# A change to a kernel

A Trainium2 kernel in raw Bass. Each change is traced through the code before it is run; then its result is given, and at the end why.

## The inputs

From the reference program:

~~~python
D_MODEL = 1024
BATCH = 1
SEQ = 256
DEPTH = 2
DEC_BATCH = 8
DEC_SEQ = 8
PAST_LEN = 2048
PAGE_SIZE = 128
PLE_DIM = 256
W_POOL = 512
POOL_WINDOWS = (2, 4, 8, 16)
N_POOL_GROUPS = 4
POOL_GROUP = W_POOL // N_POOL_GROUPS
POOL_BUF = max(POOL_WINDOWS) - 1
W_SCONV = 512
SCONV_K = 3
W_CCONV = 512
CCONV_K = 31
D_FF = 2816
N_BRANCH = 3
IN_COLS = W_POOL + 3 * W_SCONV + 2 * W_CCONV + N_BRANCH * D_MODEL
EPS = 1e-6
kernel_name = "hybrid_pool_shortconv_conformer_decoder_step"
~~~

The reference program's inputs, by name, type and shape:

~~~text
x_prompt: float32 [1, 256, 1024]
x_sample: float32 [8, 8, 1024]
p_prompt: float32 [2, 1, 256, 256]
p_sample: float32 [2, 8, 8, 256]
state_pool: float32 [2, 8, 15, 512]
state_sconv: float32 [2, 8, 2, 512]
state_cconv: float32 [2, 8, 30, 512]
g_f1_pre: float32 [2, 1024]
w_f1_gate: float32 [2, 1024, 2816]
w_f1_up: float32 [2, 1024, 2816]
w_f1_down: float32 [2, 2816, 1024]
g_f1_post: float32 [2, 1024]
g_mix_pre: float32 [2, 1024]
w_in: float32 [2, 1024, 6144]
pool_w: float32 [2, 4, 128, 128]
pool_scale: float32 [2, 512]
w_pool_out: float32 [2, 512, 1024]
sc_conv: float32 [2, 3, 512]
w_sc_out: float32 [2, 512, 1024]
cf_conv: float32 [2, 31, 512]
cf_conv_b: float32 [2, 512]
cf_ln_g: float32 [2, 512]
cf_ln_b: float32 [2, 512]
w_cf_out: float32 [2, 512, 1024]
w_o: float32 [2, 1024, 1024]
g_mix_post: float32 [2, 1024]
g_f2_pre: float32 [2, 1024]
w_f2_gate: float32 [2, 1024, 2816]
w_f2_up: float32 [2, 1024, 2816]
w_f2_down: float32 [2, 2816, 1024]
g_f2_post: float32 [2, 1024]
g_ple_pre: float32 [2, 1024]
w_ple_gate: float32 [2, 1024, 1024]
w_ple_proj: float32 [2, 256, 1024]
g_ple_post: float32 [2, 1024]
g_final: float32 [1024]
~~~

## The kernel

This version passes the check below. Parts that the changes do not touch are left out, as marked.

~~~python
from contextlib import ExitStack
import concourse.bass as bass
from concourse import mybir
F32 = mybir.dt.float32
F32R = mybir.dt.float32r
ALU = mybir.AluOpType
ACT = mybir.ActivationFunctionType
P = 128
DEPTH = 2
D = 1024
DFF = 2816
W = 512
PLE = 256
SEQ, NSEQ, SLEN = 256, 8, 8
T = SEQ + NSEQ * SLEN
TPAD = 384
DT, FT, WT, PT = D // P, DFF // P, W // P, PLE // P
# ... lines 18 to 22 left out
PHASES = [("f1_up", FT // 2, DT), ("f1_dn", DT // 2, FT // 2),
# ... lines 24 to 27 left out
          ("pg", 2, DT)]
# ... lines 29 to 34 left out
_MOVED = [("f1_up", 4 * PAIRS["f1_up"]), ("glu", 8), ("short", 8), ("pool", 4), ("bgate", 4),
          ("gate0", 8), ("out0", 8), ("gate1", 6), ("poolw", 4), ("gate1b", 2), ("out1", 8),
          ("gate2", 8), ("out2", 8), ("f2_up", 4 * PAIRS["f2_up"]), ("pg", 8)]
MOVED0 = {n: sum(k for _, k in _MOVED[:i]) for i, (n, _) in enumerate(_MOVED)}
NMOVED = sum(k for _, k in _MOVED)
_SQ = [("post1", DT), ("pre1", DT), ("ln", WT), ("post2", DT), ("pre2", DT),
       ("post3", DT), ("pre3", DT), ("post4", DT), ("pre4", DT)]
# ... lines 42 to 49 left out
SIG0 = {"f1": 0, "glu": FT, "gate0": FT + WT, "gate1": FT + WT + DT, "gate2": FT + WT + 2 * DT,
        "f2": FT + WT + 3 * DT, "pg": 2 * FT + WT + 3 * DT}
# ... lines 52 to 70 left out
def trunk(nc, x, par, side, early, w_proj, g_rows, streams, y, states):
    with ExitStack() as ctx:
        def sb(name, cols, dt=F32, where=ctx):
            return where.enter_context(nc.sbuf_tensor(name, [P, *cols], dt))
# ... lines 75 to 89 left out
        ssq = sb("ssq", [TPAD])
# ... lines 91 to 94 left out
        ones = ones_r[:, :].bitcast(F32)
# ... lines 96 to 112 left out
        bg = sb("bg", [WT, T])
# ... lines 114 to 120 left out
        gate = sb("gate", [DT, T])
        ps = ctx.enter_context(nc.psum_tensor("ps", [P, 8, 512], F32))
        STATB = 7
        bc = ps[:, STATB, 64:64 + T]
# ... lines 125 to 130 left out
        mixer_raw = gate[:, :, :].rearrange("p k t -> p (k t)")[:, 0:MIXER_W]
# ... lines 132 to 136 left out
        early_raw = bg[:, :, :].rearrange("p k t -> p (k t)")[:, 0:EARLY_W]
        proj_raw = gate[:, :, :].rearrange("p k t -> p (k t)")[:, EARLY * T:EARLY * T + PROJ]
        second_raw = [t[:, :, :].rearrange("p k t -> p (k t)")[:, 0:2 * HALF["f1_up"]].rearrange("p (h n) -> p h n", h=2)
                      for t in (gate, f)]
# ... lines 141 to 161 left out
        squared = sem("squared")
        f_out = sem("f_out")
        summed = sem("summed")
# ... lines 165 to 242 left out
        SPREAD = ("post1", "post2", "post3", "pre3", "post4")
        WIDE = (None, "pre1", "ln", "pre2")
        PIECE = [slice(c * 2 * P, (c + 1) * 2 * P) for c in range(4)]
# ... lines 246 to 250 left out
        def v_sq(L, name, m):
            return L * NSQ + (m + 1 if name is None else DT + SQ0[name] + m + 1)
# ... lines 253 to 286 left out
        CHASE_SQ = [bg[:, i, :] for i in range(WT)] + [cc[:, i, :] for i in range(WT)]
        cbuf_flat = cbuf[:, :, :].rearrange("p k w -> p (k w)")
        abuf_flat = abuf[:, :, :].rearrange("p k w -> p (k w)")
        HT = [cbuf_flat[:, i * CW:(i + 1) * CW] for i in range(4)] + [abuf_flat[:, 0:CW]]
        HT_ORDER, HT_BANK = (0, 1, 4, 2, 3), {0: 1, 1: 2, 4: 4, 2: 5, 3: 6}
        QT_BANK = (4, 5, 0, 1, 6)
        G_ROW = [hist[:, (2 if c is None else c) * CW:(3 if c is None else c + 1) * CW] for _, c in CHUNKS]
        HG = [bg[:, :, :].rearrange("p k t -> p (k t)")[:, 0:CW], cc[:, :, :].rearrange("p k t -> p (k t)")[:, 0:CW]]
        SQ_OUT = win[:, :, :].rearrange("p k w -> p (k w)")[:, 0:CW]
        SQ_OUT_DVE = cc[:, :, :].rearrange("p k t -> p (k t)")[:, CW:2 * CW]
        LAST = DEPTH - 1
        acc, fold = pmf[:, 0:len(CHUNKS)], meanw
        sbuf_flat = sbuf[:, :, :].rearrange("p k w -> p (k w)")
        H_TAIL, Q_TAIL = [sbuf_flat[:, n * CW:(n + 1) * CW].rearrange("p (m a t) -> p m a t", m=4, a=2) for n in range(2)]
        LAST_SQ = bg[:, :, :].rearrange("p k t -> p (k t)")[:, CW:CW + TPAD]
        def tokens_of(t, tail, m, chunk):
            b, c = CHUNKS[chunk]
            if c is None:
                return tail[:, m, :, :].rearrange("p a t -> p (a t)")
            return t[:, 4 * c + m, b * P:(b + 1) * P]
        POOL_X = (0, 2, 4, 6)
        win_flat = win[:, :, :].rearrange("p k w -> p (k w)")
# ... lines 309 to 314 stand in the diff
            def load_x(c, k0, k1):
                cols = slice(DT + k0 * T if k0 else 0, DT + k1 * T)
                sp.dma_start(h_all[:, cols], x[:, cols]).then_inc(x_in[c], 16)
            def load_first(c, half, n):
                src = streams["f1_up"][half // 2, :, :].rearrange("p (h n) -> p h n", h=2)
                at = half % 2
                sp.dma_start(raw[:, half:half + n, PIECE[c]], src[:, at:at + n, PIECE[c]]).then_inc(first_raw_in[c, half], 16)
            def load_second(s):
                src = streams["f1_up"][2 + s, :, :].rearrange("p (h n) -> p h n", h=2)
                sp.dma_start(second_raw[s], src).then_inc(second_in[s], 16)
            def load_pair(L, ph, pair):
                src = streams[ph]
                for s in range(2):
                    sp.wait_ge(w_lo, L * NHALF + 4 * (PAIR0[ph] + pair) + 2 * s + 2)
                    row = (L * PAIRS[ph] + pair) * 2 + s
                    sp.dma_start(raw[:, 2 * s:2 * s + 2, 0:HALF[ph]],
                                 src[bass.ds(row, 1), :, :].rearrange("a p (h n) -> (a p) h n", h=2)
                                 ).then_inc(raw_in[s], 16)
            load_x(0, 0, 1)
            load_first(0, 0, 1)
# ... lines 335 to 342 left out
            sp.dma_start(pars[:, 0:FIRST_G], par[:, 0:FIRST_G]).then_inc(pars_in, 16)
            sp.dma_start(pars[:, COUNTS:NPAR], par[:, COUNTS:NPAR]).then_inc(pars_in, 16)
# ... lines 345 to 358 left out
                    if ph == "wo":
                        sp.wait_ge(moved, v_moved(L, "out1", DT - 1))
                        sp.dma_start(early_raw, w_proj[bass.ds(L, 1), :, MIXER_W:MIXER_W + EARLY_W].rearrange("a p n -> (a p) n")).then_inc(early_proj_in, 16)
                    if ph == "f2_dn":
                        sp.wait_ge(moved, v_moved(L, "out2", DT - 1))
                        sp.dma_start(proj_raw, w_proj[bass.ds(L, 1), :, MIXER_W + EARLY_W:].rearrange("a p n -> (a p) n")).then_inc(proj_in, 16)
                        sp.wait_ge(kept_back, L + 1)
                    if n > 2:
                        with sp.Fori(0 if ph != "f1_up" else 1 if L else 2, n) as i:
                            load_pair(L, ph, i)
                    else:
                        for i in range(n):
                            load_pair(L, ph, i)
                if L + 1 < DEPTH:
                    load_pair(L + 1, "f1_up", 0)
            sp.wait_ge(stored, 16 * (DEPTH + 1))
            sp.dma_start(hist[:, 0:3 * CW], g_rows).then_inc(rows_in, 16)
            for n, i in enumerate((2, 3, 4)):
                sp.wait_ge(y_dve, n + 1)
                sp.dma_start(y[:, i * CW:(i + 1) * CW], HT[i]).then_inc(stored, 16)
# ... lines 379 to 385 stand in the diff
                pe.matmul(out, whi, rhs_hi, start=start, stop=False, skip_group_check=True)
                pe.matmul(out, whi, rhs_lo, start=False, stop=False, skip_group_check=True)
                return pe.matmul(out, wlo, rhs_hi, start=False, stop=stop, skip_group_check=True)
            def wait_half(L, ph, pair, j):
                pe.wait_ge(w_lo, v_half(L, ph, pair, j) + 4)
            def pair_of_x(L, ph, pair, moved0, between={}, stat=None, banks_free=False, xl=None, inside={}):
                for j in range(4):
                    wait_half(L, ph, pair, j)
                    if j < 3 and banks_free:
                        pass
                    else:
                        pe.wait_ge(moved, moved0 + j - 4)
                    for k in range(DT):
                        if xl is not None and j == 0:
                            pe.wait_ge(x_ready, xl + k + 1)
                        if (j, k) in inside:
                            inside[j, k](L, stat)
                        mm = products(ps[:, j, 0:T], j, k * P, x_hi[:, k, :], x_lo[:, k, :], k == 0, k == DT - 1)
                    mm.then_inc(halves_done, 1)
                    if j in between:
                        between[j](L, stat)
            def first_pair(L, ph, xl, new_hi):
# ... lines 408 to 413 left out
                def with_hi(j, k):
                    w = slice(k * P, (k + 1) * P)
                    out = ps[:, FIRST_BANKS[j], 0:T]
                    pe.matmul(out, w_hi_sb[:, j, w], x_hi[:, k, :], start=k == 0, stop=False, skip_group_check=True)
                    pe.matmul(out, w_lo_sb[:, j, w], x_hi[:, k, :], start=False, stop=False, skip_group_check=True)
                def with_lo(j, k):
                    return pe.matmul(ps[:, FIRST_BANKS[j], 0:T], w_hi_sb[:, j, k * P:(k + 1) * P], x_lo[:, k, :],
                                     start=False, stop=k == DT - 1, skip_group_check=True)
# ... lines 422 to 438 left out
                if ph == "pg":
                    pe.wait_ge(proj_act, (L + 1) * PROJ_ACT)
                for k in range(DT):
                    if ph == "pg" and k == 5:
                        if L == LAST:
# ... lines 444 to 448 left out
            def warm(n):
                for _ in range(n):
                    pe.matmul(ps[:, 0, 0:P], ones[:, :], ones[:, :], start=True, stop=True)
# ... lines 452 to 455 left out
                    mm = pe.transpose(ps[:, HT_BANK[i], m * P:(m + 1) * P], tokens_of(h, H_TAIL, m, i), ident[:, :])
                mm.then_inc(turned, 1)
            def turn_rest_of_h(L, _):
                pe.wait_ge(moved, v_moved(L, "pg", 2))
                for i in HT_ORDER[2:]:
                    turn_h(i)
            def turn_q(i, m):
                mm = pe.transpose(ps[:, QT_BANK[i], m * P:(m + 1) * P], tokens_of(f, Q_TAIL, m, i), ident[:, :])
                if m == 3:
                    mm.then_inc(q_turned, 1)
            def keep_warm(n, cols=T):
                for _ in range(n):
                    pe.matmul(ps[:, FIRST_BANKS[2], 0:cols], pw_hi[:, 0:P], p_hi[:, 0:cols], start=True, stop=True)
            def sums(L, name):
                n = WT if name == "ln" else DT
                tailed = name in TAILED
                pe.wait_ge(summed, v_sq(L, name, n - 1))
                for t in range(3):
                    mm = pe.matmul(ps[:, STATB, t:t + 1], ssq[:, t * P:(t + 1) * P], ones[:, 0:1], start=t == 0,
# ... lines 475 to 481 stand in the diff
                        mm = pe.matmul(ps[0:n, STATB, t:t + 1], sq[:, 1, t * P:t * P + n], ones[:, 0:1], start=False,
                                       stop=True, skip_group_check=True)
                mm.then_inc(stat_full, 1)
            def wide_sums(L, name):
                if name == "pre1":
                    pe.wait_ge(summed, v_sq(L, name, DT - 1))
                    pe.matmul(bc, ones, ssq[:, 0:T], start=True, stop=True).then_inc(stat_full, 1)
                    return
                pe.wait_ge(sum_split, v_sum(L, name))
                pe.matmul(bc, ones_r[:, :], sum_hi, start=True, stop=False)
                pe.matmul(bc, ones_r[:, :], sum_lo, start=False, stop=True).then_inc(stat_full, 1)
            def spread(L, name):
                pe.wait_ge(rinv_ready, v_stat(L, name))
                for t in range(3):
                    mm = pe.transpose(ps[:, STATB, 64 + t * P:64 + (t + 1) * P], rinv[:, t:t + 1].broadcast_to([P, P]),
                                      ident[:, :])
                mm.then_inc(bc_full, 1)
            def project(L, q, parts=range(3 * PT)):
                whi, wlo, at = ((mixer_hi, mixer_lo, q) if q < MIXER else
                                (early_hi, early_lo, q - MIXER) if q < EARLY else (proj_hi, proj_lo, q - EARLY))
                out = ps[:, PROJ_BANKS[q], 0:T]
                for i in parts:
# ... lines 504 to 506 left out
                    mm = pe.matmul(out, (wlo if term == 2 else whi)[:, c:c + P], pl if term == 1 else ph,
                                   start=i == 0, stop=i == 3 * PT - 1, skip_group_check=True)
# ... lines 509 to 533 left out
            def very_first_pair():
                def with_hi(j, k):
# ... lines 536 to 539 left out
                    pe.matmul(out, whi, x_hi[:, k, :], start=k == 0, stop=False, skip_group_check=True)
                    pe.matmul(out, whi, x_lo[:, k, :], start=False, stop=False, skip_group_check=True)
                def with_lo(j, k):
                    return pe.matmul(ps[:, FIRST_BANKS[j], 0:T], w_lo_sb[:, j, k * P:(k + 1) * P], x_hi[:, k, :],
                                     start=False, stop=k == DT - 1, skip_group_check=True)
# ... lines 545 to 563 left out
            def last_post4():
                L = LAST
# ... lines 566 to 570 left out
                pe.wait_ge(moved, v_moved(L, "pg", 5))
# ... lines 572 to 577 left out
                for t in range(3):
                    pe.matmul(ps[:, STATB, t:t + 1], ssq[:, t * P:(t + 1) * P], ones[:, 0:1], start=t == 0, stop=False, skip_group_check=True)
                pe.wait_ge(squared, v_sq(L, "post4", DT - 1))
                for t in range(3):
                    mm = pe.matmul(ps[:, STATB, t:t + 1], LAST_SQ[:, t * P:(t + 1) * P], ones[:, 0:1], start=False, stop=True, skip_group_check=True)
# ... lines 583 to 587 left out
            def last_sums():
                pe.wait_ge(root_ready, v_stat(LAST, "post4"))
                pe.wait_ge(fold_ready, 2)
                pe.wait_ge(moved, v_moved(LAST, "pg", DT - 1))
                for i, (b, c) in enumerate(CHUNKS):
# ... lines 593 to 596 left out
                    mm = pe.matmul(ps[:, STATB, b:b + 1], (fold if c is None else ident)[:, :], acc[:, i:i + 1],
                                   start=i == 0, stop=i >= 2, skip_group_check=True)
# ... lines 599 to 602 left out
            for L in range(DEPTH):
# ... lines 604 to 674 left out
                project(L, MIXER)
                spread(L, "post2")
                for q in range(MIXER + 1, EARLY):
                    project(L, q)
                first_pair(L, "f2_up", v_x(L, "b2", -1), (1, L, "b2"))
                pe.wait_ge(early_dve, L + 1)
                pe.wait_ge(early_act, (L + 1) * (EARLY - MIXER - 1))
                pair_of_x(L, "f2_up", 1, v_moved(L, "f2_up", 4), stat="pre2", banks_free=True, inside={(0, 7): wide_sums})
                with pe.Fori(2, PAIRS["f2_up"]) as i:
                    pair_of_x(L, "f2_up", i, v_moved(L, "f2_up", 4 * i))
                down(L, "f2_dn", v_moved(L, "f2_up", 4 * PAIRS["f2_up"] - 3), 1, 2)
                sums(L, "post3")
                pe.wait_ge(proj_split, L + 1)
                project(L, EARLY, range(4))
                spread(L, "post3")
                project(L, EARLY, range(4, 3 * PT))
                for q in range(EARLY + 1, DT):
                    project(L, q)
                pe.wait_ge(proj_act, L * PROJ_ACT + 1)
# ... lines 694 to 700 stand in the diff
                    keep_warm(WARM_X, T // 2)
            last_post4()
            last_sums()
        @block.scalar
        def _(act):
            def split(L, ph, pair, j):
                src = raw[:, j, :]
                if second_pair(L, ph, pair):
                    src = second_raw[j // 2][:, j % 2, :]
                if j % 2 == 0:
                    if second_pair(L, ph, pair):
                        act.wait_ge(second_in[j // 2], 16)
                    else:
                        act.wait_ge(raw_in[j // 2], (L * NPAIR + PAIR0[ph] + pair - 1) * 16)
                act.wait_ge(halves_done, v_half(L, ph, pair, j))
                n = HALF[ph]
                act.activation(w_hi_sb[:, j, 0:n], src[:, 0:n], ACT.Copy).then_inc(w_hi, 1)
            def square(src, L, name, m, par):
                act.wait_ge(summed, v_sq(L, name, m - 2))
                act.activation(sq[:, par, :], src, ACT.Square).then_inc(squared, 1)
            def finish_root(L, name):
# ... lines 722 to 725 left out
                act.activation(root[:, :], ps[:, STATB, 0:3], ACT.Sqrt, bias=e, scale=twice / width).then_inc(root_ready, 1)
# ... lines 727 to 733 left out
            def output(src, L, name, m, par, gain):
                square(src, L, name, m, par)
# ... lines 736 to 738 left out
            def last_output(src, L, name, m, par, gain, nxt):
                square(src, L, name, m, par)
                act.activation(f[:, m, :], src, ACT.Copy, scale=cur[:, COL[gain] + m:COL[gain] + m + 1]).then_inc(f_out, 1)
                finish_root(L, name)
                split(*nxt, 3)
            def keep_product(L, q):
                act.wait_ge(proj_done, L * DT + q + 1)
                act.activation(gate[:, q, :], ps[:, PROJ_BANKS[q], 0:T], ACT.Copy).then_inc(early_act if q < EARLY else proj_act, 1)
# ... lines 747 to 751 left out
            def chase(L, n, pre, gain):
# ... lines 753 to 758 left out
                for m in range(1, DT + 1):
# ... lines 760 to 773 left out
                    act.activation(CHASE_SQ[m - 1], h[:, m - 1, :], ACT.Square).then_inc(squared, 1)
# ... lines 775 to 782 left out
            def keep_turned(n):
                i = HT_ORDER[n]
                act.wait_ge(turned, n + 1)
                act.activation(HT[i], ps[:, HT_BANK[i], :], ACT.Copy).then_inc(h_kept, 1)
            def gain(L, q):
                c = COL["g_ple_post"] + q
                act.activation(f[:, q, :], gate[:, q, :], ACT.Copy, scale=cur[:, c:c + 1]).then_inc(gained, 1)
            def keep_norm(L, pre, ph):
                n = 2 if ph == "pg" else 3
                for j in range(2 if pre is None and L == 0 else 0, n):
                    split(L, ph, 1, j)
                if ph == "pg" and L == LAST:
                    keep_turned(0)
                    keep_turned(1)
# ... lines 797 to 800 left out
                for j in range(n, 3 if ph == "pg" else 4):
# ... lines 802 to 805 left out
            def up_step(L, ph, nxt, pair, prev_pair, split_from=0):
                for j in range(4):
                    if j >= split_from:
                        split(L, nxt, pair, j)
                    if j % 2 == 1:
                        sigmoid(sg[:, j // 2, :], ga[:, j // 2, :], L, ph, 4 * prev_pair + j - 1)
            def down_step(L, ph, nxt, pair, prev_pair, name, gain, last=False):
                for j in range(4):
                    if j >= 2:
                        act.wait_ge(halves_done, v_half(L, ph, prev_pair, j) + 4)
                        if j == 3 and last:
                            last_output(ps[:, 1, 0:T], L, name, DT - 1, 1, gain, (L, nxt, pair))
                            break
                        output(ps[:, j % 2, 0:T], L, name, 2 * prev_pair + j % 2, j % 2, gain)
                    split(L, nxt, pair, j)
# ... lines 821 to 853 left out
            def gates(L, ph, group, name, m0, nxt, pair):
                for j in range(4):
                    split(L, nxt, pair, j)
                    sigmoid(gate[:, m0 + j, :], ga[:, j % 2, :], L, group, j)
# ... lines 858 to 861 left out
            def first_split(c, j):
                half = j if (c, j) in first_raw_in else j // 2 * 2
                act.wait_ge(first_raw_in[c, half], 16)
                cols, signal = PIECE[c], first_hi if c < 3 else w_hi
                act.activation(w_hi_sb[:, j, cols], raw[:, j, cols], ACT.Copy).then_inc(signal, 1)
            def first_square(m):
                if m >= 2:
                    act.wait_ge(summed, m - 1)
                act.activation(sq[:, m % 2, :], h[:, m, :], ACT.Square).then_inc(squared, 1)
# ... lines 871 to 895 left out
            for L in range(DEPTH):
                tap_of_3 = iter(range(1, CK))
                nxt_layer = (L + 1, "f1_up", 0) if L + 1 < DEPTH else None
# ... lines 899 to 903 left out
                for pair in range(2):
                    nxt = [("glu", 1), ("short", 0)][pair]
                    for j in range(4):
                        if pair:
                            split(L, nxt[0], nxt[1], j)
# ... lines 909 to 911 left out
                for nxt in (("short", 1), ("pool", 0), ("bgate", 0), ("gate0", 0)):
                    for j in range(4):
                        split(L, *nxt, j)
                        product3(L)
                gates(L, "gate0", "gate0", "gate0", 0, "gate0", 1)
                for j in range(4):
                    split(L, "out0", 0, j)
                    sigmoid(gate[:, 4 + j, :], ga[:, j % 2, :], L, "gate0", 4 + j)
# ... lines 920 to 923 left out
                for j in range(4):
                    split(L, "gate1", 1, j)
                    sigmoid(gate[:, j, :], ga[:, j % 2, :], L, "gate1", j)
                    product3(L)
                for j in range(4):
                    split(L, "out1", 0, j)
                    sigmoid(gate[:, 4 + j, :], ga[:, j % 2, :], L, *(("gate1", 4 + j) if j < 2 else ("gate1b", j - 2)))
# ... lines 931 to 937 left out
                for j in range(4):
                    split(L, "gate2", 1, j)
                    if j < 2:
                        for t in (2 * j, 2 * j + 1):
                            act.wait_ge(ln_step, L * 3 * WT + t + 1)
                            square(cc[:, t, :], L, "ln", t, t % 2)
                    sigmoid(gate[:, j, :], ga[:, j % 2, :], L, "gate2", j)
# ... lines 945 to 953 left out
                for j in range(4):
                    split(L, "out2", 0, j)
                    sigmoid(gate[:, 4 + j, :], ga[:, j % 2, :], L, "gate2", 4 + j)
# ... lines 957 to 965 left out
                        act.activation(x_hi[:, m, :], f[:, m, :], ACT.Copy).then_inc(xhi_ready, 1)
                act.preload_act_table(ACT.Sqrt)
                split(L, "wo", 0, 3)
                for pair, nxt in ((0, ("wo", 1)), (1, ("f2_up", 0))):
                    for j in range(4):
                        if (pair, j) == (0, 1):
                            act.wait_ge(early_proj_in, L * 16 + 16)
                            act.activation(early_hi, early_raw, ACT.Copy).then_inc(early_proj_hi, 1)
                        act.wait_ge(halves_done, v_half(L, "wo", pair, j) + 4)
                        if pair == 1 and j == 3:
                            last_output(ps[:, 3, 0:T], L, "post2", DT - 1, 1, "g_mix_post", (L, "f2_up", 0))
                            break
                        output(ps[:, j, 0:T], L, "post2", 4 * pair + j, j % 2, "g_mix_post")
                        split(L, *nxt, j)
                chase(L, 1, "pre2", "g_f2_pre")
                keep_norm(L, "pre2", "f2_up")
                act.wait_ge(staged, L * 6 + 6)
                act.dma_start(states[bass.ds(L, 1), :, :].rearrange("a p n -> (a p) n"), hist[:, :]).then_inc(stored, 16)
                ffn(L, "f2_up", "f2_dn", "pg", "post3", "g_f2_post")
# ... lines 985 to 1004 stand in the diff
                    gain(L, DT - 1)
                finish_root(L, "post4")
                if nxt_layer:
                    split(*nxt_layer, 3)
                if nxt_layer:
                    chase(L, 3, "pre4", "g_next")
            for i in range(len(CHUNKS) - 1):
                act.wait_ge(h_new, i + 1)
                if i:
                    act.wait_ge(chunk_sq, i)
                act.activation(SQ_OUT, HT[i], ACT.Square, accum_out=acc[:, i:i + 1]).then_inc(chunk_sq, 1)
            finish_root(DEPTH, None)
            act.wait_ge(rinv_ready, v_stat(DEPTH, None))
            for i in range(2):
                act.wait_ge(hg_ready, i + 1)
                b = CHUNKS[i][0]
                act.activation(HG[i], HG[i], ACT.Copy, scale=rinv[:, b:b + 1]).then_inc(y_act, 1)
            for i in range(2):
                act.wait_ge(y_act, i + 1)
                act.dma_start(y[:, i * CW:(i + 1) * CW], HG[i]).then_inc(stored, 16)
            act.wait_ge(stored, 16 * (DEPTH + 1 + len(CHUNKS)))
        @block.vector
        def _(dve):
            def split(L, ph, pair, j):
                src = raw[:, j, :]
                if second_pair(L, ph, pair):
                    src = second_raw[j // 2][:, j % 2, :]
                dve.wait_ge(w_hi, v_half(L, ph, pair, j))
# ... lines 1033 to 1039 stand in the diff
                ends = name in TAILED and isinstance(m, int) and m == DT - 2
                if first:
# ... lines 1042 to 1048 stand in the diff
                dve.wait_ge(sum_part, v_sum(L, name))
                dve.tensor_tensor(sum_lo, ssq[:, 0:T], sum_hi.bitcast(F32), ALU.subtract).then_inc(sum_split, 1)
            def invert(L, name):
                dve.wait_ge(root_ready, v_stat(L, name))
                dve.reciprocal(rinv[:, :], root[:, :]).then_inc(rinv_ready, 1)
            def invert_all(L, name):
                dve.wait_ge(root_ready, v_stat(L, name))
                row = (pmf if name == "ln" else rb)[:, :]
                dve.reciprocal(row, row).then_inc(rinv_ready, 1)
            def keep_product(L, q):
                dve.wait_ge(proj_done, L * DT + q + 1)
                dve.tensor_copy(gate[:, q, :], ps[:, PROJ_BANKS[q], 0:T]).then_inc(early_dve, 1)
            def ple_h(i, scaled_step):
                c = COL["g_ple_post"] + i
                dve.scalar_tensor_tensor(h[:, i, :], scaled_step, cur[:, c:c + 1], h[:, i, :], ALU.mult, ALU.add).then_inc(h_ready, 1)
            def boundary(L, n, b, post, pre, gain, nxt):
                g = COL[gain]
                before = L * 4 * DT + n * DT
                steps = [ps[:, b, 0:T] for b in STEP_BANKS[n]]
                def step(i):
                    if i >= len(steps):
                        dve.wait_ge(h_ready, before + i - len(steps) + 1)
                    dve.tensor_tensor(steps[i % len(steps)], (f if n < 3 else gate)[:, i, :], bc, ALU.mult).then_inc(step_t, 1)
                def new_h(i):
                    dve.wait_ge(step_t, before + i + 1)
                    if n < 3:
                        dve.tensor_tensor(h[:, i, :], h[:, i, :], steps[i % len(steps)], ALU.add).then_inc(h_ready, 1)
                    else:
                        ple_h(i, steps[i % len(steps)])
                def x_low(m):
                    if m == 0:
                        dve.wait_ge(x0_hi, L * 4 + n + 1)
                    else:
                        dve.wait_ge(xhi_ready, v_xhi(L, b, m))
                    dve.scalar_tensor_tensor(x_lo[:, m, :], h[:, m, :], cur[:, g + m:g + m + 1],
# ... lines 1084 to 1095 stand in the diff
                if n == 1:
                    dve.wait_ge(early_dve, L + 1)
                step(0)
                new_h(0)
                dve.wait_ge(h_ready, before + 1)
                dve.tensor_scalar(x_hi[:, 0, :], h[:, 0, :], cur[:, g:g + 1], None, ALU.mult).then_inc(x0_hi, 1)
                step(1)
                new_h(1)
                for i in range(2, DT):
                    step(i)
                    new_h(i)
                    if i - 1 not in POOL_X:
                        x_low(i - 1)
                x_low(DT - 1)
                split(*nxt, 3)
                if n == 2:
                    for m in range(5, DT):
                        dve.wait_ge(squared, v_sq(L, pre, m))
                        if m > 5:
                            dve.wait_ge(summed, v_sq(L, pre, m - 2))
                        dve.tensor_tensor(ssq[:, 0:T], CHASE_SQ[4] if m == 5 else ssq[:, 0:T], CHASE_SQ[m], ALU.add
                                          ).then_inc(summed, 5 if m == 5 else 1)
                    dve.wait_ge(summed, v_sq(L, pre, DT - 2))
                    dve.wait_ge(pool_sq, 3 * L + 3)
                    dve.tensor_tensor(ssq[:, 0:T], ssq[:, 0:T], CHASE_SQ[0], ALU.add).then_inc(summed, 1)
                    split(L, "pg", 1, 0)
                else:
                    for m in range(DT):
                        if m == DT // 2:
                            split(nxt[0], nxt[1], 1, 0)
                        add_square(L, pre, m, None, CHASE_SQ[m])
# ... lines 1127 to 1141 left out
            def up_step(L, ph, which, nxt, pair, prev_pair, banks, split_from=0):
                for j in range(4):
# ... lines 1144 to 1148 left out
                    if j >= split_from:
                        split(L, nxt, pair, j)
            def down_step(L, nxt, pair, prev_pair, name, last=False):
                for j in range(4):
                    if j == 2 or j == 3 and not (last and name in TAILED):
                        add_square(L, name, 2 * prev_pair + j % 2, j % 2)
                    if j < 3 or not last:
                        split(L, nxt, pair, j)
# ... lines 1157 to 1175 left out
            def gate_step(L, ph, group, pair, nxt, sname, m0, banks=range(4), taps=(), short=False):
                for j in range(4):
# ... lines 1178 to 1180 left out
                    split(L, *nxt, j)
# ... lines 1182 to 1186 left out
            def long_taps(L, n):
                for _ in range(n):
# ... lines 1189 to 1193 left out
                    for i in range(2):
# ... lines 1195 to 1197 left out
                        if k == 0:
# ... lines 1199 to 1201 left out
                            dve.tensor_scalar(dst, src, cur[:, c:c + 1], cur[:, b:b + 1], ALU.mult, ALU.add).then_inc(tap, 1)
                        else:
                            dve.wait_ge(tap, L * NTAP + 2 * TAP_AT[k - 1, t] + i + 1)
                            dve.scalar_tensor_tensor(dst, src, cur[:, c:c + 1], before, ALU.mult, ALU.add).then_inc(tap, 1)
            NC3 = (2 * SK + 1) * WT
            def short_conv(L, t):
                dve.wait_ge(cv_ready, L * WT + t + 1)
                for k in range(SK):
                    c = COL["sc_conv"] + k * WT + t
                    for i in range(2):
# ... lines 1212 to 1217 left out
                        else:
                            dve.wait_ge(c3, L * NC3 + 2 * SK * t + 2 * (k - 1) + i + 1)
                            dve.scalar_tensor_tensor(dst, src, cur[:, c:c + 1], before, ALU.mult, ALU.add).then_inc(c3, 1)
            def short_gate(L, t):
                dve.wait_ge(c3, L * NC3 + 2 * SK * (t + 1))
                dve.wait_ge(moved, v_moved(L, "bgate", t))
                dve.tensor_tensor(f[:, t, :], f[:, t, :], bg[:, t, :], ALU.mult).then_inc(c3, 1)
            dve.memset(ssq[:, T:TPAD], 0.0).then_inc(w_lo, 4)
            dve.memset(ones[:, :], 1.0).then_inc(moved, 4)
# ... lines 1227 to 1229 left out
            def first_split(c, j):
                cols, signal = PIECE[c], first_lo if c < 3 else w_lo
# ... lines 1232 to 1235 left out
                dve.tensor_tensor(w_lo_sb[:, j, cols], raw[:, j, cols], w_hi_sb[:, j, cols].bitcast(F32),
# ... lines 1237 to 1246 left out
            for c in (1, 2, 3):
# ... lines 1248 to 1251 left out
                if c < 3:
                    add_square(0, None, 2 * c - 2, 0)
                    add_square(0, None, 2 * c - 1, 1)
            split(0, "f1_up", 1, 0)
            add_square(0, None, 4, 0)
            add_square(0, None, 5, 1)
            split(0, "f1_up", 1, 1)
            add_square(0, None, 6, 0)
            add_square(0, None, 7, 1)
            split_sum(0, None)
            dve.wait_ge(pars_in, 32)
            for L in range(DEPTH):
                todo = iter(TAPS)
                nxt_layer = (L + 1, "f1_up", 0) if L + 1 < DEPTH else None
# ... lines 1266 to 1272 left out
                for n, (ph, pair, nxt) in enumerate([("glu", 0, ("glu", 1)), ("glu", 1, ("short", 0)),
                                                     ("short", 0, ("short", 1)), ("short", 1, ("pool", 0))]):
                    for j in range(4):
# ... lines 1276 to 1279 left out
                        if n or j >= 3:
                            split(L, *nxt, j)
# ... lines 1282 to 1290 left out
                for j in range(4):
                    dve.wait_ge(halves_done, v_half(L, "bgate", 0, j) + 4)
                    move(bg[:, j, :], j)
# ... lines 1294 to 1299 left out
                for j in range(4):
                    dve.wait_ge(halves_done, v_half(L, "out0", 0, j) + 4)
                    for m in (2 * j, 2 * j + 1):
                        dve.wait_ge(sig, v_sig(L, "gate0", m))
                        dve.tensor_tensor(f[:, m, :], ps[:, m % 4, 0:T], gate[:, m, :], ALU.mult).then_inc(moved, 1)
# ... lines 1305 to 1319 left out
                def add_branch(b, nxt, xlo):
                    for j in range(4):
# ... lines 1322 to 1325 left out
                        for m in (2 * j, 2 * j + 1):
                            dve.wait_ge(sig, v_sig(L, f"gate{b}", m))
# ... lines 1328 to 1330 left out
                            dve.tensor_tensor(gb[:, m % 2, :], ps[:, m % 4, 0:T], gate[:, m, :], ALU.mult).then_inc(moved, 1)
# ... lines 1332 to 1334 left out
                        split(L, *nxt, j)
# ... lines 1336 to 1342 left out
                for j in range(4):
# ... lines 1344 to 1349 left out
                    if j < 2:
                        add_square(L, "ln", 2 * j, 0)
                        add_square(L, "ln", 2 * j + 1, 1)
# ... lines 1353 to 1357 left out
                for t in range(WT):
                    dve.wait_ge(ln_sig, L * WT + t + 1)
                    g, b = COL["cf_ln_g"] + t, COL["cf_ln_b"] + t
                    dve.tensor_scalar(cc[:, t, :], cc[:, t, :], cur[:, g:g + 1], cur[:, b:b + 1], ALU.mult, ALU.add).then_inc(ln_step, 1)
# ... lines 1362 to 1374 left out
                for pair, nxt in ((0, ("wo", 1)), (1, ("f2_up", 0))):
                    for j in range(4):
                        if pair == 0 or j < 3:
                            add_square(L, "post2", 4 * pair + j, j % 2)
                            split(L, *nxt, j)
                        if (pair, j) == (0, 1):
                            dve.wait_ge(early_proj_hi, L + 1)
                            dve.tensor_tensor(early_lo, early_raw, early_hi.bitcast(F32), ALU.subtract).then_inc(early_proj_split, 1)
                boundary(L, 1, "b2", "post2", "pre2", "g_f2_pre", (L, "f2_up", 0))
                keep_norm(L, 2, "pre2", "f2_up")
                ffn(L, "f2_up", "f2_dn", "pg", 1, "post3")
                boundary(L, 2, "b3", "post3", "pre3", "g_ple_pre", (L, "pg", 0))
                keep_norm(L, 3, "pre3", "pg")
                def embed(m):
                    dve.wait_ge(sig, v_sig(L, "pg", m))
                    dve.tensor_tensor(gate[:, m, :], gate[:, m, :], sg[:, m % RING3, :], ALU.mult).then_inc(ple_out, 1)
                dve.wait_ge(kept_back, L + 1)
                for m in range(DT):
                    pair, j = divmod(m, 4)
                    dve.wait_ge(halves_done, v_half(L, "pg", pair, j) + 4)
                    if m >= 2:
                        dve.wait_ge(sig, v_sig(L, "pg", m - 2))
                    move(ga[:, m % 2, :], (FIRST_BANKS if pair == 0 else range(4))[j])
                    if 1 <= m <= 4:
# ... lines 1399 to 1417 stand in the diff
                    dve.tensor_tensor(sq[:, 1, :], gate[:, DT - 1, :], gate[:, DT - 1, :], ALU.mult).then_inc(squared, 1)
                if nxt_layer:
                    boundary(L, 3, "b4", "post4", "pre4", "g_next", nxt_layer)
            invert(LAST, "post4")
            dve.wait_ge(rinv_ready, v_stat(LAST, "post4"))
            dve.wait_ge(h_kept, 5)
            for i, (b, c) in enumerate(CHUNKS):
                dve.wait_ge(q_turned, i + 1)
                dve.scalar_tensor_tensor(HT[i], ps[:, QT_BANK[i], :], rinv[:, b:b + 1], HT[i], ALU.mult, ALU.add).then_inc(h_new, 1)
            dve.wait_ge(h_new, len(CHUNKS))
            dve.scalar_tensor_tensor(SQ_OUT_DVE, HT[4], 1.0, HT[4], ALU.mult, ALU.mult, accum_out=acc[:, 4:5]).then_inc(last_chunk_sq, 1)
            invert(DEPTH, None)
            dve.wait_ge(rinv_ready, v_stat(DEPTH, None))
            dve.wait_ge(rows_in, 16)
            for i in (2, 3, 4):
                b = CHUNKS[i][0]
                dve.scalar_tensor_tensor(HT[i], HT[i], rinv[:, b:b + 1], G_ROW[i], ALU.mult, ALU.mult).then_inc(y_dve, 1)
        @block.gpsimd
        def _(pool):
# ... lines 1437 to 1453 left out
            def boundary_x(L, n):
# ... lines 1455 to 1459 left out
                if n == 2:
                    for i in (1, 2, 3):
                        wait_alone(squared, v_sq(L, "pre3", i))
                        if i > 1:
                            wait_alone(pool_sq, 3 * L + i - 1)
                        pool.tensor_tensor(CHASE_SQ[0], CHASE_SQ[0], CHASE_SQ[i], ALU.add).then_inc(pool_sq, 1)
# ... lines 1466 to 1468 left out
            def add3(L, n=1):
                for _ in range(n):
# ... lines 1471 to 1476 left out
                    pool.tensor_tensor(cc[:, 3, :], cc[:, 3, :], sg[:, k % RING3, :], ALU.add).then_inc(tap3, 1)
            def pooling(L, g):
# ... lines 1479 to 1482 left out
                for k in range(g + 1):
                    a, d = 2 * (1 << k) - 1, 1 << k
                    dst = win[:, k % 2, :]
                    pool.tensor_tensor(dst[:, a:wide], src[:, a:wide], src[:, a - d:wide - d], ALU.add).then_inc(pstep, 1)
# ... lines 1487 to 1520 left out
            for L in range(DEPTH):
# ... lines 1522 to 1574 left out
                def add_branch(b):
                    for m in range(DT):
# ... lines 1577 to 1579 left out
                        pool.tensor_tensor(f[:, m, :], f[:, m, :], gb[:, m % 2, :], ALU.add).then_inc(added, 1)
                for t in range(1, WT):
# ... lines 1582 to 1586 left out
                    pool.tensor_tensor(pmf[:, :], cc[:, 0, :] if t == 1 else pmf[:, :], cc[:, t, :], ALU.add).then_inc(ln_sum, 1)
# ... lines 1588 to 1597 left out
                pool.tensor_copy(gate[:, 0:MIXER, :], raw[:, 0:MIXER, KEPT]).then_inc(kept_back, 1)
# ... lines 1599 to 1604 left out
            wait_alone(h_ready, LAST * 4 * DT + 3 * DT)
# ... lines 1606 to 1610 left out
            for a in (0, P // 2):
                pool.tensor_tensor(fold[:, a:a + P // 2], ident[:, 0:P // 2], ident[:, P // 2:P], ALU.add).then_inc(fold_ready, 1)
# ... lines 1613 to 1616 left out
def _tiles(w, rows, cols):
    w = w.reshape(*w.shape[:-2], rows, P, cols, P)
# ... lines 1619 to 1624 left out
def _layout(i):
# ... lines 1626 to 1638 left out
    gate = lambda n: z[:, 6 * WT + n * DT:6 * WT + (n + 1) * DT]
    st["glu"], st["short"] = _slots(pairs(blk(4), blk(5))), _slots(pairs(blk(1), blk(3)))
    st["pool"], st["bgate"] = _slots(blk(0)), _slots(blk(2))
    for n, (b, w) in enumerate(((1, "w_sc_out"), (0, "w_pool_out"), (2, "w_cf_out"))):
        st[f"gate{n}"] = _slots(gate(b))
# ... lines 1644 to 1647 left out
    st["pg"] = _slots(_tiles(i["w_ple_gate"], DT, DT).swapaxes(1, 2))
    proj = _tiles(i["w_ple_proj"], PT, DT).transpose(0, 3, 2, 1, 4).reshape(DEPTH, P, -1)
    def cols(a):
        return a.reshape(-1, P).T
    nxt = np.concatenate([i["g_f1_pre"][1:], i["g_final"][None]])
    blocks = []
    for l in range(DEPTH):
        src = dict({n: i[n][l] for n, _ in _COLS if n != "g_next"}, g_next=nxt[l])
        blocks += [cols(src[n]) for n, _ in _COLS]
# ... lines 1657 to 1661 left out
    par = np.concatenate(blocks, 1)
# ... lines 1663 to 1665 left out
    x = np.concatenate([cols(i["g_f1_pre"][0]), feature_major(i["x_prompt"], i["x_sample"], DT)], 1)
# ... lines 1667 to 1678 left out
    arrays = dict(g_rows=rows, x=x, par=par, side=side, early=np.concatenate([p, pw], 2), proj=proj, **{f"w_{k}": v for k, v in st.items()})
# ... lines 1680 to 1710 left out
~~~

## The check

Each version is built for the chip and then run in the instruction-level simulator with its race detector on. The run must end, and the outputs must be finite and agree with the reference within bounds. A version can fail by a data race, a semaphore race, a deadlock, NaN or inf, wrong values, a read of memory that it has not written, or a refusal by the build. The simulator fills memory that was never written with NaN and refuses most reads of bytes that still belong to an earlier tile.

## Change 1, to the kernel above

~~~diff
--- before.py
+++ after.py
@@ -309,6 +309,7 @@
         SCALED_H = {0: pmf[:, :], 2: pmf[:, :], 4: win_flat[:, 0:T], 6: win_flat[:, T:2 * T]}
         def v_pool_x(L, n, m):
             return (L * 4 + n) * len(POOL_X) + POOL_X.index(m) + 1
+        POST4_ALONE = (5, 6)
         TAILED = ("post1", "post2", "post3", "post4")
         @block.sync
         def _(sp):
@@ -379,7 +380,7 @@
             sp.wait_ge(stored, 16 * (DEPTH + 1 + len(CHUNKS)))
         @block.tensor
         def _(pe):
-            WARM_SIG, WARM_ROOT, WARM_X = 6, 3, 9
+            WARM_ROOT, WARM_X = 3, 9
             WARM_FIRST = 9
             def products(out, w, n, rhs_hi, rhs_lo, start, stop):
                 whi, wlo = w_hi_sb[:, w, n:n + P], w_lo_sb[:, w, n:n + P]
@@ -475,7 +476,12 @@
                                    stop=not tailed, skip_group_check=True)
                 if tailed:
                     if name == "post4":
-                        keep_warm(WARM_ROOT)
+                        for m in POST4_ALONE:
+                            pe.wait_ge(squared, v_sq(L, name, m))
+                            for t in range(3):
+                                cols = min(P, T - t * P)
+                                pe.matmul(ps[0:cols, STATB, t:t + 1], bg[:, m - POST4_ALONE[0], t * P:t * P + cols], ones[:, 0:1],
+                                          start=False, stop=False, skip_group_check=True)
                     pe.wait_ge(squared, v_sq(L, name, n - 1))
                     for t in range(3):
                         n = min(P, T - t * P)
@@ -694,7 +700,6 @@
                 first_pair(L, "pg", v_x(L, "b3", -1), (2, L, "b3"))
                 pair_of_x(L, "pg", 1, v_moved(L, "pg", 4), stat="pre3", banks_free=True, inside={(0, 1): spread, (2, 0): turn_rest_of_h} if L == LAST else {(0, 1): spread})
                 if L < LAST:
-                    keep_warm(WARM_SIG)
                     sums(L, "post4")
                     keep_warm(WARM_ROOT)
                     spread(L, "post4")
@@ -985,20 +990,24 @@
                 chase(L, 2, "pre3", "g_ple_pre")
                 keep_norm(L, "pre3", "pg")
                 for m in range(DT):
-                    if m == 2:
+                    if m == (1 if nxt_layer else 2):
                         split(L, "pg", 1, 3)
+                    if nxt_layer and m in (5, DT - 1):
+                        split(*nxt_layer, 0 if m == 5 else 2)
                     sigmoid(sg[:, m % RING3, :], ga[:, m % 2, :], L, "pg", m)
                     for q in ((m - 1,) if m < 4 else (m - 1, m) if m == 4 else (m,) if m < DT - 1 else ()):
                         if q >= 0:
                             act.wait_ge(ple_out, L * DT + q + 1)
-                            square(gate[:, q, :], L, "post4", q, q % 2)
+                            if nxt_layer and q in POST4_ALONE:
+                                act.activation(bg[:, q - POST4_ALONE[0], :], gate[:, q, :], ACT.Square).then_inc(squared, 1)
+                            else:
+                                square(gate[:, q, :], L, "post4", q, q % 2)
                             if L == LAST:
                                 gain(L, q)
-                    if 4 <= m < DT - 1:
-                        if nxt_layer:
-                            split(*nxt_layer, m - 4)
-                        else:
-                            keep_turned(m - 2)
+                    if nxt_layer and m == 5:
+                        split(*nxt_layer, 1)
+                    if L == LAST and 4 <= m < DT - 1:
+                        keep_turned(m - 2)
                 act.preload_act_table(ACT.Sqrt)
                 if L == LAST:
                     act.wait_ge(ple_out, L * DT + DT)
@@ -1033,7 +1042,7 @@
                 n = HALF[ph]
                 dve.tensor_tensor(w_lo_sb[:, j, 0:n], src[:, 0:n], w_hi_sb[:, j, 0:n].bitcast(F32),
                                   ALU.subtract).then_inc(w_lo, 1)
-            def add_square(L, name, m, par, src=None):
+            def add_square(L, name, m, par, src=None, more=0):
                 dve.wait_ge(squared, v_sq(L, name, m))
                 first = isinstance(m, int) and m == 0
                 src = sq[:, par, :] if src is None else src
@@ -1042,7 +1051,7 @@
                     dve.tensor_copy(ssq[:, 0:T], src).then_inc(summed, 1)
                 else:
                     dve.wait_ge(summed, v_sq(L, name, m - 1))
-                    dve.tensor_tensor(ssq[:, 0:T], ssq[:, 0:T], src, ALU.add).then_inc(summed, 2 if ends else 1)
+                    dve.tensor_tensor(ssq[:, 0:T], ssq[:, 0:T], src, ALU.add).then_inc(summed, 2 if ends else 1 + more)
             def split_sum(L, name):
                 dve.wait_ge(summed, v_sq(L, name, (WT if name == "ln" else DT) - 1))
                 dve.tensor_copy(sum_hi, ssq[:, 0:T]).then_inc(sum_part, 1)
@@ -1084,12 +1093,10 @@
                                              x_hi[:, m, :].bitcast(F32), ALU.mult, ALU.subtract
                                              ).then_inc(x_ready, 2 if m - 1 in POOL_X else 1)
                 if n == 3:
-                    split(*nxt, 1)
+                    split(*nxt, 2)
                 invert(L, post)
                 if n == 1:
                     keep_product(L, MIXER)
-                if n == 3:
-                    split(*nxt, 2)
                 dve.wait_ge(bc_full, v_bc(L, post))
                 if n < 3:
                     dve.wait_ge(f_out, v_f(L, n, DT - 1))
@@ -1399,19 +1406,25 @@
                         embed(m - 1)
                     if 2 <= m <= 4:
                         add_square(L, "post4", m - 2, m % 2)
-                    if m >= 4:
+                    if nxt_layer and m == 5:
+                        add_square(L, "post4", 3, 1)
+                        add_square(L, "post4", 4, 0, more=3)
+                    if m >= 4 and L == LAST:
                         add_square(L, "post4", m - 1, (m - 1) % 2)
-                        if L == LAST and m == DT - 1:
+                        if m == DT - 1:
                             dve.wait_ge(summed, v_sq(L, "post4", m))
                             dve.tensor_copy(ssq[:, T:TPAD], ssq[:, 2 * P:T]).then_inc(tail_summed, 1)
+                    if m >= 4:
                         embed(m)
-                    if m in (1, 3):
-                        split(L, "pg", 1, 2 if m == 1 else 3)
-                    if m == 5 and nxt_layer:
-                        split(*nxt_layer, 0)
+                    if m == 1:
+                        split(L, "pg", 1, 2)
+                    if m == (2 if nxt_layer else 3):
+                        split(L, "pg", 1, 3)
+                    if m in (5, 6) and nxt_layer:
+                        split(*nxt_layer, m - 5)
                 dve.wait_ge(ple_out, L * DT + DT)
-                dve.wait_ge(summed, v_sq(L, "post4", DT - 3))
                 if L == LAST:
+                    dve.wait_ge(summed, v_sq(L, "post4", DT - 3))
                     dve.tensor_tensor(LAST_SQ[:, 0:T], gate[:, DT - 1, :], gate[:, DT - 1, :], ALU.mult)
                     dve.tensor_tensor(LAST_SQ[:, T:TPAD], gate[:, DT - 1, 2 * P:T], gate[:, DT - 1, 2 * P:T], ALU.mult).then_inc(squared, 1)
                 else:
~~~

### Trace

1. Hunks in order.
 - Trunk scope: `POST4_ALONE = (5, 6)` is added.
 - PE: `WARM_SIG` is dropped.
 - PE `sums`: for post4, three warm matmuls become waits on `squared` and matmuls of `bg[:, 0]`, `bg[:, 1]` into bank 7, columns 0 to 2.
 - PE layer loop: `keep_warm(WARM_SIG)` goes.
 - ACT pg loop: for layer 0, squares 5 and 6 go to `bg`, and the `pg` split 3 and `nxt_layer` splits move.
 - DVE `add_square`: gains `more`.
 - DVE `boundary` n=3: one split of `nxt` (2) instead of two.
 - DVE pg loop: layer 0 adds squares 0 to 4 only, its splits move, and the `summed` wait becomes LAST only.

2. Names and bounds. `POST4_ALONE` stands in the scope that all engine blocks close over. In `sums`, `n` is still DT=8 when `v_sq(L, name, n - 1)` is formed, since the new loop binds only `m`, `t` and `cols`. The `cols` values are 128, 128, 64; the last slice is 256:320 and T=320, so `bg` is not overrun. `bg` and `ones` are F32 in SBUF, the same kinds of operand as the existing `sq[:, 1, ...]` matmul. Legal.

3. PSUM accumulation. The `ssq` matmul at t=0 has `start=True` with 128 output partitions. The Trainium skill's PSUM page says that clears the bits of the bank over all four quadrants. Matmuls t=1 and 2 then overwrite and set their columns; the `bg` matmuls with `start=False` add, and the `sq` ones add last. For t=2 the 64 partitions are two quadrants whose bits are set. `ssq[:, T:TPAD]` is zero in layer 0. The sum is 0..4 + 5 + 6 + 7.

4. Do the `summed` counts agree? Layer 0: at m=2, 3, 4 DVE adds squares 0, 1, 2; at m=5 it adds 3, then 4 with `more=3`. Index 4 is not DT-2, so `ends` is false and the step is 1+3=4: 4+4=8 for post4. `sums` waits for v_sq(post4, 7), the eighth count. Formerly six single steps and the double at m=6 also gave 8. Closed.

5. Can `squared` be met by the wrong increment? PE waits for six, seven and eight counts. ACT gives 0 to 6, DVE gives 7. DVE no longer adds squares 5 and 6, so it no longer waits for them directly. Before its own square it waits `ple_out` >= 8, hence `embed(7)`, which waits `sig` for sigmoid 7. On ACT, sigmoid 7 (m=7) follows square 6 (m=6) and square 5 (m=5). The Trainium skill calls ACT's queue strict FIFO, and the kernel already relies on one engine's increments arriving in order. DVE's increment is therefore behind ACT's seven; the sixth count is square 5. Closed by `dve.wait_ge(sig, v_sig(L, "pg", m))`.

6. Is `bg` free at square 5? Its last users are pre3's CHASE_SQ[0..3]: Pool folds 1 to 3 into 0, and DVE adds 0 after `pool_sq` >= 3L+3, signalling `summed`. ACT's square 4 waits `summed` >= v_sq(post4, 2), beyond that add, before square 5 is issued. Pool and DVE reads are both behind it. `early_raw` was consumed back in `wo`. Closed.

7. Who overwrites `bg` next? `chase(L, 3, "pre4", ...)` writes CHASE_SQ[0] and [1] on ACT, after `finish_root(L, "post4")`, whose activation reads bank 7. Its wait lines are left out, but the unchanged read of post4's statistics must follow `stat_full`, raised by the last matmul of `sums`, behind the `bg` reads in PE order. The fresh overlap closes here.

8. The removed wait before `sq[:, 1, :]`. Last readers and writers of half 1 are ACT's square 3 and DVE's add 3. Add 4 on DVE waits `summed` >= v_sq(post4, 3), so add 3 is complete long before. ACT's squares 5 and 6 no longer touch `sq`. Closed.

9. Does PE now enter bank 7 too early? `sums` may start after add 4, while DVE still moves m=6 and 7 from banks 2 and 3. A `move` reads one PSUM bank; a second PSUM tensor input would read zeros by the PSUM page, so the norm factor cannot come from `bc` in that instruction. DVE's reads of `bc` in boundary 2 precede the loop. Its `ssq` reads are safe, as DVE rewrites `ssq` for pre4 only after `bc_full`. The remaining `keep_warm` comes after `sums`, behind square 7, hence after all moves.

10. Split order, layer 0. ACT: pg 3 before sigmoid 1; next 0 before sigmoid 5, 1 after square 5, 2 before sigmoid 7, 3 after the root. DVE: pg 2 at m=1, pg 3 at m=2; next 0 at m=5, 1 at m=6, 2 in `boundary`, 3 later in it. Both run in order, so the `w_hi` and `w_lo` values match slot for slot.

11. Is there a cycle? At m=2 DVE needs `w_hi` of pg 3; ACT waits for pg pair 0's half 3, which PE gives without DVE's moves. At m=5 DVE adds 3 and 4: square 4 needs `ple_out` 5 (embed 4, at m=4) and `summed` of add 2 (m=4). Then `embed(5)` needs sigmoid 5, behind ACT's split next 0, which needs pg pair 1 half 0 (already moved at m=4) and `raw_in`; SP's load waits only for pg `w_lo` values given by m=2. At m=6 `embed(6)` needs square 5 (`ple_out` 6, given) and split next 1. At m=7 split next 2 needs half 2 of pg pair 1, which move 6 has already awaited. No cycle.

12. LAST. ACT's split stays at m=2, DVE's at m=3, `keep_turned(m - 2)` at 4 to 6, adds and the tail copy as before, and the `summed` wait is kept. `sums` with post4 is called only for L < LAST.

13. Forecast. The riskiest new access is the PE read of `bg`, guarded by a count that DVE also raises; sigmoid 7's `sig` behind squares 5 and 6 closes it. Values, counts and order hold, so a pass is expected, with slight doubt over the left-out waits.

Verdict before the run: it passes the check (chance of passing: 84 in 100).

### Result

The version passed the check.

## Why change 1 passed

A near version deadlocked:

~~~text
DeadlockException: Deadlock detected!
simulate(): machine quiescent with 60 timeline(s) still parked — deadlock:
  core 0 I-10575: parked on SemWait { wait: SyncWait { sync_type: semaphore, id: 132, ant_name: Some("root_ready"), wait_mode: sem_ge_imm, wait_value: Some(9), wait_reg: None }, receive_overhead_ns: 7 }
  core 0 I-12666: parked on SemWait { wait: SyncWait { sync_type: semaphore, id: 158, ant_name: Some("gh_ready"), wait_mode: sem_ge_imm, wait_value: Some(13), wait_reg: None }, receive_overhead_ns: 8 }
[cut]
~~~

From that version to this one:

~~~diff
--- before.py
+++ after.py
@@ -480,6 +480,6 @@
                             pe.wait_ge(squared, v_sq(L, name, m))
                             for t in range(3):
-                                n = min(P, T - t * P)
-                                pe.matmul(ps[0:n, STATB, t:t + 1], bg[:, m - POST4_ALONE[0], t * P:t * P + n], ones[:, 0:1],
+                                cols = min(P, T - t * P)
+                                pe.matmul(ps[0:cols, STATB, t:t + 1], bg[:, m - POST4_ALONE[0], t * P:t * P + cols], ones[:, 0:1],
                                           start=False, stop=False, skip_group_check=True)
                     pe.wait_ge(squared, v_sq(L, name, n - 1))
~~~

In `sums`, `n` starts as `WT if name == "ln" else DT`, so it is 8 for post4. It is read again after the new loop in `pe.wait_ge(squared, v_sq(L, name, n - 1))`. The new loop is safe because it slices with its own name, `cols = min(P, T - t * P)`, so the wait still asks for the eighth post4 square.

The near version wrote `n = min(P, T - t * P)` inside the loop. T is 320, so the last trip leaves n = 64, and the wait asks for 64 counts from the post4 base instead of 8, which is 56 too many. Only eight squares past that base exist before `mm.then_inc(stat_full, 1)`, and later squares depend on that statistic. PE therefore parks, and so does the root that likely waits for `stat_full`.

The message shows `root_ready` parked at 9. Counting the unnamed first statistic and then `_SQ`, post4 of layer 0 is the ninth, so this is likely DVE's `invert`. `gh_ready` is likely downstream; its lines are left out.

The rule comes from the code: a Python name rebound while tracing changes every later wait built from it. The older `n = min(P, T - t * P)` is harmless because it stands after that wait.

The trace in hindsight. The forecast was right. Step 2 decided it: it says `n` "is still DT=8" at the wait because the loop binds only `m`, `t` and `cols`, which is exactly where the near version differs. Steps 4 and 5 give the matching counts: 4 + 4 = 8 on `summed`, and six, seven, eight on `squared`.

Step 7 rests on left-out lines of `chase` and `finish_root`, and step 11 on left-out lines of `first_pair`. Step 9's inference about what `move` reads is a guess, since its body is left out.

The pass settles, for the simulator, the doubts over left-out waits on `bg` and over a cycle in the moved splits. It settles nothing about the chip (not run).

To carry over. When a loop is inserted before an existing wait, check whether a name assigned in the loop also feeds that wait's value, and compute the value after the last trip.
